# Staging of the kept PSUM sums for the final residual add and RMSNorm at the end of the dense expert phase

A Trainium2 kernel in Tile, reviewed for correctness before it was run.

## The reference

~~~python
import math
import jax, jax.numpy as jnp
from jax import lax
import numpy as np
D_MODEL = 1024
BATCH = 1
SEQ = 1024
DEPTH = 1
CHUNK = 64
MIX_WIDTH = D_MODEL
ATT_WIDTH = MIX_WIDTH // 2
GMLP_WIDTH = MIX_WIDTH - ATT_WIDTH
ATT_HEAD_DIM = 64
ATT_VDIM = 2 * ATT_HEAD_DIM
ATT_HEADS = ATT_WIDTH // ATT_VDIM
Q_BLOCK = 128
GMLP_BLOCK = 128
GMLP_GROUPS = 4
GMLP_GROUP_DIM = GMLP_WIDTH // GMLP_GROUPS
IN_WIDTH = 3 * ATT_WIDTH + 2 * GMLP_WIDTH
PEER_HEADS = 8
PEER_KEYS = 128
PEER_EXPERTS = PEER_KEYS * PEER_KEYS
PEER_TOPK = 16
PEER_QDIM = 256
PEER_HALF = PEER_QDIM // 2
PEER_TOKEN_BLOCK = 128
EPS = 1e-6
kernel_name = 'hybrid_diffattn_gmlp_peer_block'
def rmsnorm(x, g):
    xf = x.astype(jnp.float32)
    y = xf * lax.rsqrt(jnp.mean(xf * xf, axis=-1, keepdims=True) + EPS)
    return (y * g.astype(jnp.float32)).astype(x.dtype)
def alibi_slopes(n):
    return 2.0 ** (-8.0 * jnp.arange(1, n + 1, dtype=jnp.float32) / n)
def diff_attention(q, k, v, lam, slopes):
    B, S = q.shape[0], q.shape[1]
    nb = S // Q_BLOCK
    k_pos = jnp.arange(S)
    qb = (q * (ATT_HEAD_DIM ** -0.5)).reshape(B, nb, Q_BLOCK, ATT_HEADS, 2, ATT_HEAD_DIM)
    qb = qb.transpose(1, 0, 2, 3, 4, 5)
    def block(args):
        q_blk, i = args
        q_pos = i * Q_BLOCK + jnp.arange(Q_BLOCK)
        allowed = (k_pos[None, :] // CHUNK) <= (q_pos[:, None] // CHUNK)
        dist = jnp.abs(q_pos[:, None] - k_pos[None, :]).astype(jnp.float32)
        bias = -slopes[:, None, None] * dist[None]
        s = jnp.einsum('bqhmd,bkhmd->bhmqk', q_blk, k).astype(jnp.float32)
        s = jnp.where(allowed, s + bias[None, :, None], -jnp.inf)
        p = jax.nn.softmax(s, axis=-1)
        a = p[:, :, 0] - lam * p[:, :, 1]
        return jnp.einsum('bhqk,bkhe->bqhe', a.astype(v.dtype), v)
    o = lax.map(block, (qb, jnp.arange(nb)))
    return o.transpose(1, 0, 2, 3, 4).reshape(B, S, ATT_HEADS, ATT_VDIM)
def spatial_gating(u, gv, w_s, b_s, g_v, g_out):
    B, S = u.shape[0], u.shape[1]
    nc = S // GMLP_BLOCK
    shp = (B, nc, GMLP_BLOCK, GMLP_GROUPS, GMLP_GROUP_DIM)
    gshp = (GMLP_GROUPS, GMLP_GROUP_DIM)
    gv = rmsnorm(gv.reshape(shp), g_v.reshape(gshp))
    mask = jnp.tril(jnp.ones((GMLP_BLOCK, GMLP_BLOCK), dtype=bool))
    w = jnp.where(mask[None], w_s, jnp.zeros_like(w_s))
    gate = jnp.einsum('gts,bnsgc->bntgc', w.astype(gv.dtype), gv) + b_s.T[None, None, :, :, None]
    y = rmsnorm(u.reshape(shp) * gate, g_out.reshape(gshp))
    return y.reshape(B, S, GMLP_WIDTH)
def peer(xn, w_q, sub_keys, w_u, w_v):
    B, S, D = xn.shape
    T = B * S
    xt = xn.reshape(T // PEER_TOKEN_BLOCK, PEER_TOKEN_BLOCK, D)
    K = PEER_TOPK
    def block(xb):
        q = (xb @ w_q).reshape(PEER_TOKEN_BLOCK, PEER_HEADS, 2, PEER_HALF)
        s = jnp.einsum('thpd,hpnd->thpn', q, sub_keys).astype(jnp.float32)
        vals, idx = lax.top_k(s, K)
        cand = vals[:, :, 0, :, None] + vals[:, :, 1, None, :]
        best, flat = lax.top_k(cand.reshape(PEER_TOKEN_BLOCK, PEER_HEADS, K * K), K)
        i1 = jnp.take_along_axis(idx[:, :, 0], flat // K, axis=-1)
        i2 = jnp.take_along_axis(idx[:, :, 1], flat % K, axis=-1)
        expert = i1 * PEER_KEYS + i2
        g = jax.nn.softmax(best, axis=-1)
        h = jnp.einsum('thkd,td->thk', w_u[expert], xb)
        a = (g * jax.nn.gelu(h.astype(jnp.float32))).astype(xb.dtype)
        return jnp.einsum('thk,thkd->td', a, w_v[expert])
    return lax.map(block, xt).reshape(B, S, D)
def setup_inputs(seed: int = 0) -> dict:
    key = jax.random.key(seed)
    ks = jax.random.split(key, 20)
    f32 = jnp.float32
    nrm = lambda k, shp, sc: jax.random.normal(k, shp, f32) * sc
    return {
        'x': nrm(ks[0], (BATCH, SEQ, D_MODEL), 1.0),
        'w_in': nrm(ks[1], (DEPTH, D_MODEL, IN_WIDTH), D_MODEL ** -0.5),
        'lam_q1': nrm(ks[2], (DEPTH, ATT_HEAD_DIM), 0.1),
        'lam_k1': nrm(ks[3], (DEPTH, ATT_HEAD_DIM), 0.1),
        'lam_q2': nrm(ks[4], (DEPTH, ATT_HEAD_DIM), 0.1),
        'lam_k2': nrm(ks[5], (DEPTH, ATT_HEAD_DIM), 0.1),
        'g_subln': 1.0 + nrm(ks[6], (DEPTH, ATT_VDIM), 0.02),
        'w_s': nrm(ks[7], (DEPTH, GMLP_GROUPS, GMLP_BLOCK, GMLP_BLOCK), GMLP_BLOCK ** -0.5),
        'b_s': 1.0 + nrm(ks[8], (DEPTH, GMLP_GROUPS, GMLP_BLOCK), 0.02),
        'g_gv': 1.0 + nrm(ks[9], (DEPTH, GMLP_WIDTH), 0.02),
        'g_gout': 1.0 + nrm(ks[10], (DEPTH, GMLP_WIDTH), 0.02),
        'w_out': nrm(ks[11], (DEPTH, MIX_WIDTH, D_MODEL), MIX_WIDTH ** -0.5),
        'g_mix': 1.0 + nrm(ks[12], (DEPTH, D_MODEL), 0.02),
        'g_ffn': 1.0 + nrm(ks[13], (DEPTH, D_MODEL), 0.02),
        'peer_wq': nrm(ks[14], (DEPTH, D_MODEL, PEER_HEADS * PEER_QDIM), D_MODEL ** -0.5),
        'peer_keys': nrm(ks[15], (DEPTH, PEER_HEADS, 2, PEER_KEYS, PEER_HALF), PEER_HALF ** -0.5),
        'peer_wu': nrm(ks[16], (DEPTH, PEER_EXPERTS, D_MODEL), D_MODEL ** -0.5),
        'peer_wv': nrm(ks[17], (DEPTH, PEER_EXPERTS, D_MODEL), PEER_HEADS ** -0.5),
        'g_final': 1.0 + nrm(ks[18], (D_MODEL,), 0.02),
    }
def reference(x, w_in, lam_q1, lam_k1, lam_q2, lam_k2, g_subln, w_s, b_s, g_gv, g_gout,
              w_out, g_mix, g_ffn, peer_wq, peer_keys, peer_wu, peer_wv, g_final):
    B, S, _ = x.shape
    slopes = alibi_slopes(ATT_HEADS)
    splits = [ATT_WIDTH, 2 * ATT_WIDTH, 3 * ATT_WIDTH, 3 * ATT_WIDTH + GMLP_WIDTH]
    for l in range(DEPTH):
        h = rmsnorm(x, g_mix[l])
        p = h @ w_in[l]
        q, k, v, u, gv = jnp.split(p, splits, axis=-1)
        q = q.reshape(B, S, ATT_HEADS, 2, ATT_HEAD_DIM)
        k = k.reshape(B, S, ATT_HEADS, 2, ATT_HEAD_DIM)
        v = v.reshape(B, S, ATT_HEADS, ATT_VDIM)
        lam_init = 0.8 - 0.6 * math.exp(-0.3 * l)
        lam = (jnp.exp(jnp.sum(lam_q1[l] * lam_k1[l]).astype(jnp.float32))
               - jnp.exp(jnp.sum(lam_q2[l] * lam_k2[l]).astype(jnp.float32)) + lam_init)
        o = diff_attention(q, k, v, lam, slopes)
        o = rmsnorm(o, g_subln[l]) * (1.0 - lam_init)
        y = spatial_gating(jax.nn.gelu(u), jax.nn.gelu(gv), w_s[l], b_s[l], g_gv[l], g_gout[l])
        mix = jnp.concatenate([o.reshape(B, S, ATT_WIDTH), y], axis=-1)
        x = x + mix @ w_out[l]
        x = x + peer(rmsnorm(x, g_ffn[l]), peer_wq[l], peer_keys[l], peer_wu[l], peer_wv[l])
    return rmsnorm(x, g_final)
_drawn_inputs = setup_inputs
def setup_inputs(seed=0):
    import zlib
    import numpy as np
    out = dict(_drawn_inputs(seed))
    spreads = {}
    factors = {'g_subln': 10.582,
     'b_s': 26.703,
     'g_gv': 21.018,
     'g_gout': 8.636,
     'g_ffn': 8.732,
     'g_final': 8.42}
    for name, (base, spread) in spreads.items():
        noise = np.random.default_rng([zlib.crc32(name.encode()), seed]).standard_normal(out[name].shape)
        drawn = base * np.exp(spread * noise) if base else spread * noise
        out[name] = __import__('jax').numpy.asarray(drawn.astype(out[name].dtype))
    for name, factor in factors.items():
        out[name] = (out[name] * factor).astype(out[name].dtype)
    return out
~~~

## The kernel before

This version deadlocked:

~~~text
DeadlockException: Deadlock detected!
Tile dx4_18492 (needed by I-18493, InstDMACopy from kernel.py::684) is waiting for a slot of tag 'vl' of pool 'd1' (bufs=1); all of that tag's slots are held by dx2_18480.
If the tiles on a line above must be live at the same time, raise bufs= for their tag or give some of them another tag.
  line 741, in kernel: with _tile.TileContext(nc, **TCK) as tc:
~~~

Parts that the change does not touch are left out, as marked.

~~~python
from contextlib import ExitStack
import concourse.bass as bass
import concourse.tile as tile
from concourse import mybir
from concourse.masks import make_identity
F32 = mybir.dt.float32
F32R = mybir.dt.float32r
BF16 = mybir.dt.bfloat16
I32 = mybir.dt.int32
U32 = mybir.dt.uint32
AF = mybir.ActivationFunctionType
ALU = mybir.AluOpType
AX = mybir.AxisListType
PSUM = bass.MemoryType.PSUM
DRAM = bass.MemoryType.DRAM
P = 128
D = 1024
NT = 1024
NB = NT // P
DC = D // P
HD = 64
NH = 4
PH = 8
K = 16
NPAIR = PH * K
EPS = 1e-6
SLOPES = [2.0 ** (-8.0 * (h + 1) / NH) for h in range(NH)]
LAM_INIT = 0.2
NEG = -1e30
PASSES = [[0, 1], [2, 3], [4, 5], [6, 7]]
PW = 2
GATHER = [0, 1, 6, 7]
DENSE = [2, 3, 4, 5]
ND = len(DENSE)
TD = ND * P
TB = 16
NTB = TD // TB
GRP = 4
KEPT = 6
FRONT_POOL = 1.0
WS = 3
# ... lines 42 to 44 left out
PLAN = "A0:34 A0:01g2 B0 Y0 D0 S0 X T0 u0 A1:34201 A2:20134 M1 B1 Y1 D1 S1 A3:01234 B2 M2 T1 Y2 M3 D2 B3 S2 T2 G1 Y3 Z G2 D3 S3 T3"
SEQ = "d u1 v0 v1 u6 v6 u7 v7"
GAT = 5
GAT2 = 3
X4 = 2
UG = {3: 3, 4: 2}
WP = 3
MIXED = "v1 u6 v6 u7 v7"
OH2 = "d"
OH1 = "da"
TCK = dict(schedule_with_timeline_sim=True)
def peer_block(tc, d):
    nc = tc.nc
    dve, act, pe, pool, sp = nc.vector, nc.scalar, nc.tensor, nc.gpsimd, nc.sync
    with ExitStack() as ctx:
        E = ctx.enter_context
        cp = E(tc.tile_pool(name="consts", bufs=1))
        dram = E(tc.tile_pool(name="scratch", bufs=1, space=DRAM))
        smg = E(tc.tile_pool(name="smallg", bufs=2))
        gat = E(tc.tile_pool(name="gather", bufs=GAT))
        gxn = E(tc.tile_pool(name="gxn", bufs=1))
        sel = E(tc.tile_pool(name="sel", bufs=6))
        def col(pool_, name, n):
            t = pool_.tile([P, n], F32, name="c_" + name)
            sp.dma_start(t, d[name])
            return t
        def row(pool_, name, n):
            t = pool_.tile([P, n], F32, name="r_" + name)
            sp.dma_start(t, d[name].partition_broadcast(P))
            return t
        ident = cp.tile([P, P], F32, name="ident")
# ... lines 76 to 78 left out
        def lo_eng(kind, share):
            n = lo_n[kind] = lo_n.get(kind, 0) + 1
            return pool if int(n * share) != int((n - 1) * share) else dve
        def rsqrt(ms, n, inv, name, sm):
            v = sm.tile([P, 8], F32, name=name + "_v", tag="rs_v")[:, :n]
            y = sm.tile([P, 8], F32, name=name + "_y", tag="rs_y")[:, :n]
            t = sm.tile([P, 8], F32, name=name + "_t", tag="rs_t")[:, :n]
# ... lines 86 to 93 left out
        def transpose_split(src, sc, hi, lo, i, pp, tag, name, qs=(0, 1)):
            ts_ = slice(i * P, (i + 1) * P)
            for n, q in enumerate(qs):
                pt = pp.tile([P, 512], F32, name=f"{name}p{q}", tag=tag)
# ... lines 98 to 107 left out
        x1_d = [dram.tile([P, D], F32, name=f"x1_{b}") for b in range(NB)]
        gd = dram.tile([P, NTB, P, TB], F32, name="gd")
        sel_t = {}
        rs2_t = {}
        def front():
            fs = ExitStack()
            E2 = fs.enter_context
            accp = E2(tc.tile_pool(name="accp", bufs=4, space=PSUM))
            smp = E2(tc.tile_pool(name="smp", bufs=3, space=PSUM))
            vpsp = E2(tc.tile_pool(name="vpsp", bufs=1, space=PSUM))
            kv = E2(tc.tile_pool(name="kv", bufs=1))
            sm = E2(tc.tile_pool(name="small", bufs=4))
            tpool = E2(tc.tile_pool(name="tp", bufs=2))
            wp = E2(tc.tile_pool(name="wp", bufs=WP))
            f1 = E2(tc.tile_pool(name="f1", bufs=1))
            f2 = E2(tc.tile_pool(name="f2", bufs=2))
            f4 = E2(tc.tile_pool(name="f4", bufs=X4))
# ... lines 125 to 129 left out
            wsT = kv.tile([P, 4, P], F32, name="wsT")
# ... lines 131 to 133 left out
            wo_sc = kv.tile([P, DC], F32, name="wo_sc")
            dve.tensor_scalar(wo_sc[:, 0:4], gsub[:, 0:1].to_broadcast([P, 4]), 1.0 - LAM_INIT, None, ALU.mult)
            dve.tensor_copy(wo_sc[:, 4:8], ggout)
            base_i = gat.tile([P, NT], I32, name="base_i", tag="gat")
            base = kv.tile([P, NT], F32, name="base")
# ... lines 139 to 142 left out
            io_i = kv.tile([P, K], I32, name="io_i")
            iota16 = kv.tile([P, K], BF16, name="iota16")
            pool.iota(io_i, pattern=[[1, K]], base=0, channel_multiplier=0)
            dve.tensor_copy(iota16, io_i)
            lamv = gat.tile([P, 4 * HD], F32, name="lamv", tag="gat")
            sp.dma_start(lamv, d["lam"].partition_broadcast(P))
            lj = kv.tile([P, HD], F32, name="lj")
            ls = kv.tile([P, 2], F32, name="ls")
# ... lines 151 to 153 left out
            le = kv.tile([P, 2], F32, name="le")
            act.activation(le, ls, AF.Exp)
            neglam = kv.tile([P, 1], F32, name="neglam")
            dve.scalar_tensor_tensor(neglam, le[:, 1:2], -LAM_INIT, le[:, 0:1], op0=ALU.add, op1=ALU.subtract)
            att = ExitStack()
            a1 = att.enter_context(tc.tile_pool(name="a1", bufs=1))
            a2 = att.enter_context(tc.tile_pool(name="a2", bufs=2))
            a4 = att.enter_context(tc.tile_pool(name="a4", bufs=4))
            kT = a1.tile([P, NH, NT], F32, name="kT")
            vv = [a1.tile([P, 512], F32, name=f"v{b}") for b in range(NB)]
            wss = ExitStack()
            ws = wss.enter_context(tc.tile_pool(name="ws", bufs=WS))
            wsl = wss.enter_context(tc.tile_pool(name="wsl", bufs=1))
            S = {}
            def split_w(src, name):
                hi = ws.tile([P, 512], F32R, name=name + "h", tag="wh")
                lo = ws.tile([P, 512], F32R, name=name + "l", tag="wl")
# ... lines 171 to 173 left out
            def pieces(src, name, whole):
                for q in range(DC // 2):
                    wr = wp.tile([P, 2, 512], F32, name=f"{name}_{q}", tag="wraw")
                    sp.dma_start(wr, src(q))
                    for j in range(2):
                        w = wr[:, j, :]
                        yield (q * 2 + j, (w, None) if whole else split_w(w, f"{name}_{q}_{j}"))
            def mm(ps, s_, m_, first, last, **kw):
                ops = [(0, 0)] if s_[1] is None else [(0, 0), (0, 1), (1, 0)]
                for n, (i, j) in enumerate(ops):
                    pe.matmul(ps, s_[i], m_[j], start=first and n == 0, stop=last and n == len(ops) - 1, **kw)
            def pair(name, stage):
                if stage[1] != "0":
                    return tpool.tile([P, DC, PW * P], F32, name=name, tag="t"), None
                return [q.tile([P, DC, PW * P], F32R, name=name + x, tag="t") for q, x in ((tpool, "h"), (wsl, "l"))]
            def cut(T, *ix):
                return [t if t is None else t[ix] for t in T]
            def at(i):
                return slice(i * P, (i + 1) * P)
            def project(T, src, name, blocks):
                ps = [accp.tile([P, 512], F32, name=f"{name}_{b}", tag="acc") for b in blocks]
# ... lines 195 to 198 left out
            def rms4(srcs, name, scale=None):
                n = 4 * len(srcs)
                m4 = sm.tile([P, 8], F32, name=name + "m", tag="m4")[:, :n]
                jk = f2.tile([P, D], BF16, name=name + "j", tag="jk", bufs=1)
                for g in range(n):
                    gs = slice(g % 4 * P, (g % 4 + 1) * P)
                    act.activation(jk[:, gs], srcs[g // 4][:, gs], AF.Square, accum_out=m4[:, g:g + 1],
                                   scale=1.0 if scale is None else scale[:, g:g + 1])
                return rsqrt(m4, n, 1.0 / P, name, sm)
            def gmlp(p, pp=smp, tag="smp"):
                bl = PASSES[p]
                r4 = rms4([S[4, b] for b in bl], f"rg{p}")
                for i, b in enumerate(bl):
# ... lines 212 to 216 left out
                    pg = pp.tile([P, 512], F32, name=f"pg{b}", tag=tag)
# ... lines 218 to 229 left out
            def norm_x(p):
                xT = pair(f"xT{p}", f"A{p}")
                xt = {}
                ms = sm.tile([P, PW], F32, name=f"ms_{p}", tag="ms")
                for i, b in enumerate(PASSES[p]):
                    xt[b] = f4.tile([P, D], F32, name=f"x_{b}", tag="x4k")
                    sp.dma_start(xt[b], d["x"][b * P:(b + 1) * P, :])
                    jk = f2.tile([P, D], BF16, name=f"jk_{b}", tag="jk", bufs=1)
                    act.activation(jk, xt[b], AF.Square, accum_out=ms[:, i:i + 1])
                r = rsqrt(ms, PW, 1.0 / D, f"rx{p}", sm)
                for i, b in enumerate(PASSES[p]):
                    act.activation(xt[b], xt[b], AF.Copy, scale=r[:, i:i + 1])
                    transpose_split(xt[b], gmix, xT[0], xT[1], i, accp, "acc", f"xT{b}")
                return xT
            def stage_a(p, order):
# ... lines 245 to 250 left out
                def natural(c):
                    ps = project(xT, lambda q: d["w_in"][:, q * 2:q * 2 + 2, c * 512:(c + 1) * 512], f"wi{p}_{c}", blocks)
                    for i, b in enumerate(blocks):
                        if c == 2:
                            act.activation(vv[b], ps[i], AF.Copy)
                        else:
                            t = a2.tile([P, 512], F32, name=f"ug{c}_{b}", tag=f"ug{c}", bufs=UG[c])
                            act.activation(t, ps[i], AF.Gelu_apprx_tanh)
                            S[c, b] = t
                def transposed(c):
                    ps = [accp.tile([P, 512], F32, name=f"qk{p}_{c}_{i}", tag="acc") for i in range(2)]
# ... lines 262 to 267 left out
                    if c == 0:
                        S["q", p] = a2.tile([P, NH, PW * P], F32, name=f"qT{p}", tag="qT")
                        for h in range(NH):
                            act.activation(S["q", p][:, h, :nt], ps[h // 2][:, (h % 2) * nt:(h % 2) * nt + nt], AF.Copy,
                                           scale=HD ** -0.5 / SLOPES[h])
                    else:
                        for h in range(0, NH, 2):
                            act.activation(kT[:, h:h + 2, t0:t0 + nt],
                                           ps[h // 2][:, :2 * nt].rearrange("p (a b) -> p a b", a=2), AF.Copy)
                for c in order:
                    if c == "g":
                        gmlp(p, accp, "acc")
                    elif c in "01":
                        transposed(int(c))
                    else:
                        natural(int(c))
            def stage_b(p):
# ... lines 285 to 289 left out
                def scores(b, h):
                    L = (b + 1) * P
                    bi = blocks.index(b)
                    z = sm.tile([P, 2], F32, name=f"z{b}_{h}", tag="z")
                    pm = []
                    for m in range(2):
                        t = a4.tile([P, NT], F32, name=f"t{b}_{h}_{m}", tag="t")
                        nm = sm.tile([P, 2], F32, name=f"nm{b}_{h}_{m}", tag="nm")
                        nq = (L + 511) // 512
                        for q in range(nq):
                            l0, l1 = q * 512, min(L, q * 512 + 512)
                            s_ps = smp.tile([P, 512], F32, name=f"s{b}_{h}_{m}_{q}", tag="smp")
                            pe.matmul(s_ps[:, :l1 - l0], S["q", p][m * HD:(m + 1) * HD, h, bi * P:(bi + 1) * P],
                                      kT[m * HD:(m + 1) * HD, h, l0:l1], start=True, stop=True)
                            dve.tensor_tensor_reduce(t[:, l0:l1], s_ps[:, :l1 - l0],
# ... lines 305 to 311 left out
                def values(b, h):
                    L = (b + 1) * P
                    pm, z = pend.pop((b, h))
                    if h == 0:
                        mix[b] = a2.tile([P, 512], F32, name=f"mix{b}", tag="mo")
                        S["iz", b] = sm.tile([P, NH], F32, name=f"iz{b}", tag="iz")
                        S["o", b] = smp.tile([P, 512], F32, name=f"ops{b}", tag="smp")
                    iz, o_ps = S["iz", b], S["o", b]
                    cz = sm.tile([P, 1], F32, name=f"cz{b}_{h}", tag="cz")
# ... lines 321 to 324 left out
                    for k0 in range(0, b + 1, 4):
                        kn = min(4, b + 1 - k0)
                        pt = smp.tile([P, 512], F32, name=f"at{b}_{h}_{k0}", tag="smp")
                        for j in range(kn):
                            pe.transpose(pt[:, j * P:(j + 1) * P], pm[0][:, (k0 + j) * P:(k0 + j + 1) * P], ident)
                        aT = a2.tile([P, 512], F32, name=f"aT{b}_{h}_{k0}", tag="aT")
# ... lines 331 to 334 left out
                    if h == NH - 1:
                        r4 = rms4([o_ps], f"ro{b}", iz)
                        f = sm.tile([P, NH], F32, name=f"fo{b}", tag="fo")
# ... lines 338 to 352 left out
            def stage_d(p):
                blocks = PASSES[p]
                x1 = {b: f4.tile([P, D], F32, name=f"x1_{b}", tag="x4k") for b in blocks}
# ... lines 356 to 363 left out
                ms = sm.tile([P, PW], F32, name=f"ms2_{p}", tag="ms")
                for i, b in enumerate(blocks):
                    sp.dma_start(x1_d[b], x1[b])
                    jk = f2.tile([P, D], BF16, name=f"jk2_{b}", tag="jk", bufs=1)
                    act.activation(jk, x1[b], AF.Square, accum_out=ms[:, i:i + 1])
                rs2 = sel.tile([P, PW], F32, name=f"rs2_{p}", tag="rs2")
                dve.tensor_copy(rs2, rsqrt(ms, PW, 1.0 / D, f"rf{p}", sm))
                for i, b in enumerate(blocks):
                    rs2_t[b] = rs2[:, i:i + 1]
                    act.activation(x1[b], x1[b], AF.Copy, scale=rs2_t[b])
                    pp, tag = (accp, "acc") if p == len(PASSES) - 1 else (smp, "smp")
                    transpose_split(x1[b], gffn, sT[0], sT[1], i, pp, tag, f"sT{b}")
                S["sT", p] = sT
            def stage_s(p):
                blocks = PASSES[p]
                for b in blocks:
                    vi = f2.tile([P, 2, PH, 2, K], F32, name=f"vi{b}", tag="vi")
                    S["vi", b] = (vi[:, 0], vi[:, 1].bitcast(U32))
                T = S["sT", p]
                nt = len(blocks) * P
                def query(c):
                    kt = f2.tile([P, 4, P], F32, name=f"kt{p}_{c}", tag="kt")
                    sp.dma_start(kt, d["keys"][:, c * 4:(c + 1) * 4, :])
                    ps = [accp.tile([P, 512], F32, name=f"pq{p}_{c}_{i}", tag="acc") for i in range(2)]
# ... lines 388 to 392 left out
                    qT = f2.tile([P, 4, PW * P], F32, name=f"sq{p}_{c}", tag="sq")
# ... lines 394 to 396 left out
                def top(c, kt, qT):
                    for i, b in enumerate(blocks):
                        vals, idxs = S["vi", b]
                        ps = accp.tile([P, 512], F32, name=f"ss{b}_{c}", tag="acc")
                        for q in range(4):
                            pe.matmul(ps[:, q * P:(q + 1) * P], qT[:, q, at(i)], kt[:, q, :], start=True, stop=True)
                        for q in range(4):
# ... lines 404 to 406 left out
                            rep = sm.tile([P, P], F32, name=f"rep{b}_{c}_{q}", tag="rep", bufs=2)
# ... lines 408 to 411 left out
                            dve.max_index(i_[:, 8:16], v_[:, 8:16], rep)
                last = None
                for c in range(4):
                    cur = c, *query(c)
                    if last:
                        top(*last)
                    last = cur
                top(*last)
            def select(b):
                vals, idxs = S["vi", b]
                n = NPAIR
                v1, v2 = vals[:, :, 0, :], vals[:, :, 1, :]
                cand = f1.tile([P, PH, 64], F32, name=f"cand{b}", tag="cand")
# ... lines 425 to 431 left out
                best = f1.tile([P, PH, K], F32, name=f"best{b}", tag="best")
                pos = f1.tile([P, PH, K], U32, name=f"pos{b}", tag="pos")
                for h in range(PH):
# ... lines 435 to 437 left out
                    rep = sm.tile([P, P], F32, name=f"rc{b}_{h}", tag="rep", bufs=2)[:, :64]
# ... lines 439 to 441 left out
                pf, ii, jj, t, m56 = [f1.tile([P, n], BF16, name=f"{x}{b}", tag=x) for x in ("pf", "ii", "jj", "tt", "m56")]
# ... lines 443 to 454 left out
                idb = f1.tile([P, PH, 2, K], BF16, name=f"idb{b}", tag="idb")
                dve.tensor_copy(idb, idxs)
                got = []
                for w, (nm, src) in enumerate((("i", ii), ("j", jj))):
                    oh = f1.tile([P, PH, K, K], BF16, name=f"oh{nm}{b}", tag="oh")
# ... lines 460 to 463 left out
                    if w == 0:
                        r = sel.tile([P, n], F32, name=f"ri{b}", tag="ri")
                    elif b in DENSE:
                        r = sel.tile([P, n], F32, name=f"rj{b}", tag="rj", bufs=ND)
                    else:
                        r = f1.tile([P, n], F32, name=f"rj{b}", tag="rjg")
# ... lines 470 to 473 left out
                g = sel.tile([P, n], F32, name=f"g{b}", tag="g")
# ... lines 475 to 477 left out
                zs = sm.tile([P, PH], F32, name=f"zs{b}", tag="zs")
                dve.tensor_reduce(zs, g3, axis=AX.X, op=ALU.add)
                dve.reciprocal(zs, zs)
                dve.tensor_tensor(g3, g3, zs.unsqueeze(2).to_broadcast([P, PH, K]), ALU.mult)
                if b in GATHER:
                    dve.scalar_tensor_tensor(got[0], got[0], 128.0, got[1], op0=ALU.mult, op1=ALU.add)
                sel_t[b] = (got[0], got[1], g)
            def stage_t(p):
                for b in PASSES[p]:
                    select(b)
            steps = {"B": stage_b, "D": stage_d, "S": stage_s, "T": stage_t, "M": gmlp, "Y": stage_y}
            for w in PLAN.split():
                if w == "X":
                    wss.close()
                elif w == "Z":
                    att.close()
                elif w == "G1":
                    gates(G1B, vpsp, "vps", G1)
                elif w == "G2":
                    gates([b for b in DENSE if b not in G1B], smp, "smp", G2)
                elif w[0] in "uv":
                    (gather_u if w[0] == "u" else gather_v)(int(w[1:]))
                elif w[0] == "A":
                    stage_a(int(w[1]), w[3:])
                else:
                    steps[w[0]](int(w[1]))
            fs.close()
        def gates(blocks, pp, tag, bufs):
            gs = ExitStack()
            g1 = gs.enter_context(tc.tile_pool(name="g1", bufs=1))
            io_i = g1.tile([P, P], I32, name="dio")
            iota = g1.tile([P, P], F32, name="iota")
            pool.iota(io_i, pattern=[[1, P]], base=0, channel_multiplier=0)
            dve.tensor_copy(iota, io_i)
            for b in blocks:
                bi = DENSE.index(b)
                gT = g1.tile([P, 4, P], F32, name=f"gT{b}", tag="gT", bufs=bufs["gt"])
                for k_, s_ in enumerate(sel_t[b]):
                    pt = pp.tile([P, 512], F32, name=f"gt{b}_{k_}", tag=tag)
                    pe.transpose(pt[:, 0:P], s_, ident)
                    act.activation(gT[:, k_, :], pt[:, 0:P], AF.Copy)
                dve.tensor_scalar(gT[:, 3, :], gT[:, 2, :], -1.0, None, ALU.mult)
                for c in range(P // TB):
                    ci = bi * (P // TB) + c
                    st = g1.tile([P, P, TB], F32, name=f"st{ci}", tag="st", bufs=bufs["st"])
                    for t0 in range(0, TB, 4):
                        t_ = c * TB + t0
                        oh2 = g1.tile([P, 4, P], F32, name=f"oh2_{ci}_{t0}", tag="oh2", bufs=bufs["o2"])
                        oh1 = g1.tile([P, 4, P], F32, name=f"oh1_{ci}_{t0}", tag="oh1", bufs=bufs["o1"])
                        i4 = gT[:, 1, t_:t_ + 4].unsqueeze(2).to_broadcast([P, 4, P])
                        o4 = iota.unsqueeze(1).to_broadcast([P, 4, P])
                        n4 = (ci * TB + t0) // 4
                        e2 = OH2[n4 % len(OH2)]
                        if e2 == "d":
                            dve.tensor_tensor(oh2, i4, o4, ALU.is_equal)
                        elif e2 == "q":
                            pool.tensor_tensor(oh2, i4, o4, ALU.subtract)
                            dve.tensor_scalar(oh2, oh2, 0.0, None, ALU.is_equal)
                        else:
                            if e2 == "p":
                                pool.tensor_tensor(oh2, i4, o4, ALU.subtract)
                                act.activation(oh2, oh2, AF.Abs)
                            else:
                                for j in range(4):
                                    act.activation(oh2[:, j, :], iota, AF.Abs, scale=-1.0, bias=gT[:, 1, t_ + j:t_ + j + 1])
                            act.activation(oh2, oh2, AF.Relu, scale=-1.0, bias=1.0)
                        for j in range(4):
                            if OH1[(n4 * 4 + j) % len(OH1)] == "d":
                                dve.tensor_scalar(oh1[:, j, :], iota, gT[:, 0, t_ + j:t_ + j + 1],
                                                  gT[:, 2, t_ + j:t_ + j + 1], ALU.is_equal, ALU.mult)
                            else:
                                act.activation(oh1[:, j, :], iota, AF.Abs, scale=-1.0, bias=gT[:, 0, t_ + j:t_ + j + 1])
                                act.activation(oh1[:, j, :], oh1[:, j, :], AF.Relu, scale=gT[:, 3, t_ + j:t_ + j + 1],
                                               bias=gT[:, 2, t_ + j:t_ + j + 1])
                        pg = pp.tile([P, 512], F32, name=f"pgg{ci}_{t0}", tag=tag)
                        for j in range(4):
                            pe.matmul(pg[:, j * P:(j + 1) * P], oh2[:, j, :], oh1[:, j, :], start=True, stop=True)
                        act.activation(st[:, :, t0:t0 + 4], pg.rearrange("p (t i) -> p i t", t=4), AF.Copy)
                    sp.dma_start(gd[:, ci], st)
            gs.close()
        ring = [0]
        def fetch(b, src, ix, nm):
            k_ = ring[0] % (GAT + GAT2)
            ring[0] += 1
            if f"{src[2]}{b}" in MIXED and k_ >= GAT:
                t = gat2.tile([P, D], F32, name=f"{nm}", tag="gat2")
            else:
                t = gat.tile([P, D], F32, name=f"{nm}", tag="gat")
            pool.indirect_dma_start(out=t, out_offset=None, in_=d[src],
                                    in_offset=bass.IndirectOffsetOnAxis(ap=ix, axis=0))
            return t
        G = {}
        def gather_u(b):
            n = NPAIR
            ef, _, g = sel_t[b]
            idx = gxn.tile([P, n], I32, name=f"idx{b}", tag="idx", bufs=2)
            dve.tensor_copy(idx, ef)
            xn = gxn.tile([P, D], F32, name=f"xn{b}", tag="xn")
            x1 = gat.tile([P, D], F32, name=f"gx1{b}", tag="gat")
            pool.dma_start(x1, x1_d[b])
            gr = gat.tile([P, D], F32, name=f"gr{b}", tag="gat")
            pool.dma_start(gr, d["g_ffn_row"].partition_broadcast(P))
            dve.scalar_tensor_tensor(xn, x1, rs2_t[b], gr, op0=ALU.mult, op1=ALU.mult)
            h = gxn.tile([P, n], F32, name=f"h{b}", tag="h")
            for j in range(n):
                t = fetch(b, "w_u", idx[:, j:j + 1], f"u{b}_{j}")
                dve.tensor_tensor_reduce(t, t, xn, 1.0, 0.0, ALU.mult, ALU.add, h[:, j:j + 1])
            a = gxn.tile([P, n], F32, name=f"a{b}", tag="a")
            act.activation(a, h, AF.Gelu_apprx_tanh)
            dve.tensor_tensor(a, a, g, ALU.mult)
            G[b] = a, idx
        def gather_v(b):
            n = NPAIR
            a, idx = G[b]
            y = gxn.tile([P, D], F32, name=f"y{b}", tag="xn")
            pool.dma_start(y, x1_d[b])
            for j in range(n):
                t = fetch(b, "w_v", idx[:, j:j + 1], f"v{b}_{j}")
                dve.scalar_tensor_tensor(y, t, a[:, j:j + 1], y, op0=ALU.mult, op1=ALU.add)
            ms = smg.tile([P, 2], F32, name=f"msg_{b}", tag="msg")
            jk = gxn.tile([P, D], BF16, name=f"jk3_{b}", tag="jk", bufs=1)
            act.activation(jk, y, AF.Square, accum_out=ms[:, 0:1])
            r = rsqrt(ms[:, 0:1], 1, 1.0 / D, f"rl{b}", smg)
            gf = gat.tile([P, D], F32, name=f"gf{b}", tag="gat")
            pool.dma_start(gf, d["g_final"].partition_broadcast(P))
            dve.scalar_tensor_tensor(y, y, r, gf, op0=ALU.mult, op1=ALU.mult)
            sp.dma_start(d["out"][b * P:(b + 1) * P, :], y)
        def dense():
            fs = ExitStack()
            E2 = fs.enter_context
            hop = E2(tc.tile_pool(name="hop", bufs=2, space=PSUM, reuse_waits="tile"))
            yps = E2(tc.tile_pool(name="yps", bufs=1, space=PSUM, reuse_waits="tile"))
            d1 = E2(tc.tile_pool(name="d1", bufs=1, reuse_waits="tile"))
            d2 = E2(tc.tile_pool(name="d2", bufs=2, reuse_waits="tile"))
            dA = E2(tc.tile_pool(name="dA", bufs=GRP, reuse_waits="tile"))
            smd = E2(tc.tile_pool(name="smalld", bufs=2))
            xh = d1.tile([P, DC, TD], F32R, name="xh")
            xl = d1.tile([P, DC, TD], F32R, name="xl")
            for i, b in enumerate(DENSE):
                xs = d2.tile([P, D], F32, name=f"dxs{b}", tag="ur")
                sp.dma_start(xs, x1_d[b])
                act.activation(xs, xs, AF.Copy, scale=rs2_t[b])
                transpose_split(xs, gffn, xh, xl, i, hop, "ho", f"dT{b}")
            outs = [(bi, hf) for bi in range(ND) for hf in range(2)]
            stay, turn = outs[:KEPT], outs[KEPT:]
            acc = {}
            for b in sorted({DENSE[o[0]] for o in turn}):
                acc[b] = d1.tile([P, D], F32, name=f"dacc{b}")
                sp.dma_start(acc[b], x1_d[b])
            kept = {o: yps.tile([P, 512], F32, name=f"y{o[0]}_{o[1]}") for o in stay}
            NG = P // GRP
            def product(ps, o, e, av, first, last):
                ah, al, vh, vl = av
                bs, hs = slice(o[0] * P, (o[0] + 1) * P), slice(o[1] * 512, (o[1] + 1) * 512)
                pe.matmul(ps, ah[:, bs], vh[:, hs], start=first, stop=False, skip_group_check=True)
                pe.matmul(ps, ah[:, bs], vl[:, hs], start=False, stop=False, skip_group_check=True)
                pe.matmul(ps, al[:, bs], vh[:, hs], start=False, stop=last, skip_group_check=True)
            for gi in range(NG):
                if gi % 2 == 0:
                    gg = d2.tile([P, NTB, 2 * GRP, TB], F32, name=f"gg{gi}", tag="gg")
                    sp.dma_start(gg, gd[:, :, gi * GRP:(gi + 2) * GRP, :])
                vh = d1.tile([P, GRP, D], F32R, name=f"vh{gi}", tag="vh")
                vl = d1.tile([P, GRP, D], F32R, name=f"vl{gi}", tag="vl")
                av = []
                for k_ in range(GRP):
                    e = gi * GRP + k_
                    ur = d2.tile([P, D], F32, name=f"ur{e}", tag="ur")
                    sp.dma_start(ur, d["w_uT"][e])
                    uh = d2.tile([P, D], F32R, name=f"uh{e}", tag="uh")
                    ul = d2.tile([P, D], F32R, name=f"ul{e}", tag="ul")
                    act.activation(uh, ur, AF.Copy)
                    dve.tensor_tensor(ul, ur, uh, ALU.subtract)
                    hp = hop.tile([P, 512], F32, name=f"hp{e}", tag="ho")
                    for dc in range(DC):
                        ds_ = slice(dc * P, (dc + 1) * P)
                        pe.matmul(hp[:, :TD], uh[:, ds_], xh[:, dc, :], start=(dc == 0), stop=False)
                        pe.matmul(hp[:, :TD], uh[:, ds_], xl[:, dc, :], start=False, stop=False)
                        pe.matmul(hp[:, :TD], ul[:, ds_], xh[:, dc, :], start=False, stop=(dc == DC - 1))
                    ga = d2.tile([P, NTB, TB], F32, name=f"ga{e}", tag="ga")
                    gf = ga.rearrange("p a b -> p (a b)")
                    act.activation(gf, hp[:, :TD], AF.Gelu_apprx_tanh)
                    dve.tensor_tensor(ga, ga, gg[:, :, gi % 2 * GRP + k_, :], ALU.mult)
                    a_h = dA.tile([P, TD], F32R, name=f"ah{e}", tag="ah")
                    a_l = dA.tile([P, TD], F32R, name=f"al{e}", tag="al")
                    act.activation(a_h, gf, AF.Copy)
                    dve.tensor_tensor(a_l, gf, a_h, ALU.subtract)
                    vr = d2.tile([P, D], F32, name=f"vr{e}", tag="vr")
                    sp.dma_start(vr, d["w_v"][e * P:(e + 1) * P, :])
                    act.activation(vh[:, k_, :], vr, AF.Copy)
                    dve.tensor_tensor(vl[:, k_, :], vr, vh[:, k_, :], ALU.subtract)
                    av.append((a_h, a_l, vh[:, k_, :], vl[:, k_, :]))
                for k_ in range(GRP):
                    for o in stay:
                        product(kept[o], o, gi * GRP + k_, av[k_], gi + k_ == 0, gi == NG - 1 and k_ == GRP - 1)
                for o in turn:
                    op = hop.tile([P, 512], F32, name=f"op{gi}_{o[0]}_{o[1]}", tag="ho")
                    for k_ in range(GRP):
                        product(op, o, gi * GRP + k_, av[k_], k_ == 0, k_ == GRP - 1)
                    y = acc[DENSE[o[0]]][:, o[1] * 512:(o[1] + 1) * 512]
                    dve.tensor_tensor(y, y, op, ALU.add)
            gfin = d2.tile([P, D], F32, name="gfin", tag="ur")
            sp.dma_start(gfin, d["g_final"].partition_broadcast(P))
            ms = smd.tile([P, ND], F32, name="ms3", tag="ms")
            for bi, b in enumerate(DENSE):
                if b not in acc:
                    acc[b] = d1.tile([P, D], F32, name=f"dx{b}", tag="vh" if bi % 2 else "vl")
                    sp.dma_start(acc[b], x1_d[b])
                for hf in range(2):
                    if (bi, hf) in kept:
                        y = acc[b][:, hf * 512:(hf + 1) * 512]
                        dve.tensor_tensor(y, y, kept[bi, hf], ALU.add)
                jk = d2.tile([P, D], BF16, name=f"jk3_{b}", tag="ga")
                act.activation(jk, acc[b], AF.Square, accum_out=ms[:, bi:bi + 1])
            r = rsqrt(ms, ND, 1.0 / D, "rl", smd)
            for bi, b in enumerate(DENSE):
                dve.scalar_tensor_tensor(acc[b], acc[b], r[:, bi:bi + 1], gfin, op0=ALU.mult, op1=ALU.mult)
                sp.dma_start(d["out"][b * P:(b + 1) * P, :], acc[b])
            fs.close()
        front()
        gat2 = E(tc.tile_pool(name="gather2", bufs=GAT2))
        for w in SEQ.split():
            if w == "d":
                dense()
            else:
                (gather_u if w[0] == "u" else gather_v)(int(w[1:]))
def _layouts(inputs):
    import numpy as np
    c = np.ascontiguousarray
    def chunked(a):
        return c(a.reshape(-1, P, a.shape[-1]).transpose(1, 0, 2))
    i = {k: np.asarray(v) for k, v in inputs.items()}
    r = {}
    r["x"] = c(i["x"].reshape(NT, D))
    r["w_in"] = chunked(i["w_in"][0])
    r["w_out"] = chunked(i["w_out"][0])
    r["g_mix"] = c(i["g_mix"][0].reshape(DC, P).T)
    r["g_ffn"] = c(i["g_ffn"][0].reshape(DC, P).T)
    r["g_ffn_row"] = c(i["g_ffn"][0])
    r["g_final"] = c(i["g_final"])
    r["g_gv"] = c(i["g_gv"][0])
    r["g_subln"] = c(i["g_subln"][0].reshape(P, 1))
    r["g_gout"] = c(i["g_gout"][0].reshape(4, P).T)
    r["b_s"] = c(i["b_s"][0].T)
    r["lam"] = np.concatenate([i["lam_q1"][0], i["lam_k1"][0], i["lam_q2"][0], i["lam_k2"][0]])
    r["w_s"] = c(i["w_s"][0].transpose(2, 0, 1))
    r["w_q"] = chunked(i["peer_wq"][0])
    r["keys"] = c(i["peer_keys"][0].reshape(16, P, P).transpose(2, 0, 1))
    r["w_u"] = c(i["peer_wu"][0])
    r["w_v"] = c(i["peer_wv"][0])
    r["w_uT"] = c(i["peer_wu"][0].reshape(P, P, DC, P).transpose(0, 3, 2, 1).reshape(P, P, D))
    return r
def kernel(**inputs):
    import numpy as _np
    import concourse.bacc as _bacc
    import concourse.tile as _tile
    from concourse import mybir as _mybir
    from concourse.bass_utils import run_bass_kernel_spmd as _run
    nc = _bacc.Bacc("TRN2", target_bir_lowering=False, num_devices=1)
    arrays, d = {}, {}
    for name, a in _layouts(inputs).items():
        arrays[f"in_{name}_dram"] = a
        d[name] = nc.dram_tensor(f"in_{name}_dram", a.shape, _mybir.dt.from_np(a.dtype), kind="ExternalInput").ap()
    d["out"] = nc.dram_tensor("out_0_dram", (NT, D), _mybir.dt.from_np(_np.dtype("float32")), kind="ExternalOutput").ap()
    with _tile.TileContext(nc, **TCK) as tc:
        peer_block(tc, d)
    r = _run(nc, [arrays], core_ids=[0])
    return r.results[0]["out_0_dram"].reshape(1, NT, D)
~~~

## The change

The dense phase keeps six of its eight output halves in PSUM for the whole expert loop, so at the end three token blocks need an SBUF tile holding their residual rows before the sums are added. The change takes one tile of the `vh` tag, whose slot is free once the last value matrices are consumed, and gives each block one 1024-column row of it. The rest of the tail is unchanged: add the kept sums, square and reduce, scale by the reciprocal root mean square and `g_final`, and store.

~~~diff
--- before.py
+++ after.py
@@ -677,11 +677,12 @@
                     dve.tensor_tensor(y, y, op, ALU.add)
             gfin = d2.tile([P, D], F32, name="gfin", tag="ur")
             sp.dma_start(gfin, d["g_final"].partition_broadcast(P))
             ms = smd.tile([P, ND], F32, name="ms3", tag="ms")
+            last = d1.tile([P, GRP, D], F32, name="last", tag="vh")
             for bi, b in enumerate(DENSE):
                 if b not in acc:
-                    acc[b] = d1.tile([P, D], F32, name=f"dx{b}", tag="vh" if bi % 2 else "vl")
+                    acc[b] = last[:, bi, :]
                     sp.dma_start(acc[b], x1_d[b])
                 for hf in range(2):
                     if (bi, hf) in kept:
                         y = acc[b][:, hf * 512:(hf + 1) * 512]
~~~

## The check

The check is the build for the chip, then a run in the instruction-level simulator with its race detector on. The run must end, and the outputs must be finite and agree with the reference within bounds. The ways it can end:

A. it passes
B. a data race: two accesses to the same memory (SBUF, PSUM or DRAM) that nothing orders, a PSUM bank conflict among them
C. a semaphore race: a wait that different increments can meet, or an increment or clear that is not ordered with a wait and can change what the wait sees
D. deadlock or hang: instructions wait on each other for ever, whether the build finds the cycle, the simulator stops, or the run times out
E. NaN or inf turns up in an output or on the way
F. wrong values: finite, but they differ from the reference by more than the check allows
G. a read of memory that was never written or still holds another tile's data, or an access out of bounds
H. the build refuses the kernel: no space, an operand or instruction that the hardware rules do not allow, or a check of the builder such as low-precision accumulation
I. the chip stops the program with an error

## The review, before the run

**Slots of the new tile.** `outs` has eight entries. `KEPT = 6` leaves `turn` as (3,0) and (3,1), so only block 5 has a `dacc` tile. The tail therefore needs residual tiles for blocks 2, 3 and 4, at `bi` 0, 1 and 2.

The old code mapped these to `vl`, `vh`, `vl` with one slot each. All three must live until `r = rsqrt(ms, ND, ...)`, which reads every column of `ms`, so the third could never get a slot.

`last = d1.tile([P, GRP, D], F32, name="last", tag="vh")` is now the only tail request on `vh`, and `vl` gets none. Its predecessor is `vh31`, which is freed by the final `product` matmuls and by the subtraction that reads `vh[:, k_, :]`. Neither depends on the tail, so there is no cycle.

**Other waits that could still deadlock.**
- `gfin` takes one of two `ur` slots, after the `ur` tiles of the loop are consumed.
- `jk` takes `ga` slots, two deep, and each is freed by its own activation.
- The gather chain has `a` at one slot. `a1` waits for `v0` to finish with `a0`. `v0` needs the `xn` slot, which `u1` frees after its reductions without needing `a1`, so the chain resolves.
- `idx` is two deep. The `xn` order xn0, xn1, y0, y1, xn6 and onwards is serial.
- The earlier report named only `dx4`, and `dx2` already held `vl`. The front and the expert loop had therefore been scheduled.

**Shape and bounds.** `last` is 4 × 1024 × 4 B = 16 KiB per partition, equal to the `vh` tile, so the pool does not grow. `bi` reaches 2 in the new branch. Row 3 is neither written nor read, because block 5 uses `dacc5`. `last[:, bi, :]` is a `[P, D]` view, and the later `acc[b][:, hf * 512:(hf + 1) * 512]` slices it the way `product` slices `vh[:, k_, :]`.

**Ordering on the shared slot.** Three DMAs on the SP queue write disjoint rows. The first must wait for the release of `vh31`. Even if only that one carries the wait, the later ones issue behind it on the same sequencer. This is the place that deserves the least trust, since one slot is now filled by several DMAs under `reuse_waits="tile"`. The loop already fills `vh` in four slices under the same setting, through ACT.

After the load, each row is read and rewritten by the DVE add, read by the ACT square, scaled by DVE and read by the store. All are tracked tile accesses.

**PSUM.** `hop` has 2 banks and `yps` has 6, which makes 8. Each `kept` tile is a full bank of 512 fp32. Per the Trainium skill's PSUM page, `first_mm` clears a whole bank's written bits over the quadrants written. No other accumulation group shares a kept bank, so its sum survives. `start` fires only at `gi + k_ == 0`. DVE reads `kept` only after the group's last matmul.

**dtype.** `last` is F32 in a slot that held F32R, and no matmul reads it, so no rounded-input rule applies.

**Space.** Dense pools come to about 152 KiB, `gather` 20, `gather2` 12, and `gxn` plus `sel` about 17. With constants this is close to, but under, the roughly 208 KiB that the skill's SBUF page gives as usable. The sizes are the same as in the version that reached scheduling.

**Values.** Each block gets x1 plus its two halves exactly once. Blocks 2 to 4 add `kept`. Block 5 accumulated `op` into `dacc5` in the loop, and `(bi, hf) in kept` skips it. All four columns of `ms` are written. `gelu` matches the tanh form, and the three-product split keeps the matmuls accurate.

**Gather routing.** `MIXED` does not contain "u0", so `gat2` is never referenced before it is opened.

Chances: A 0.88, B 0.02, C 0.01, D 0.03, E 0.01, F 0.03, G 0.01, H 0.01, I 0.00.

Forecast: A

## The result

The version passed the check. It also gave the right result on a Trainium2 chip.

## Why

**What failed before.** `outs` lists (0,0), (0,1), up to (3,1), and `KEPT = 6` leaves only (3,0) and (3,1) in `turn`. `acc` therefore holds only block `DENSE[3] = 5` when the tail starts. Blocks 2, 3 and 4 each need a tile.

The old line chose `tag="vh" if bi % 2 else "vl"`, so block 2 asked for `vl`, block 3 for `vh` and block 4 for `vl`. Pool `d1` has one buffer for each tag.

In code order `dx2` comes first and `dx4` two passes of the `bi` loop later. `dx2` is last used in the second loop, by `dve.scalar_tensor_tensor(acc[b], acc[b], r[:, bi:bi + 1], ...)` and the store. That loop needs `r = rsqrt(ms, ND, ...)`, which needs all four columns of `ms`, and column 2 is written from `dx4`. So `dx4` waited for the slot of `dx2`, and the last use of `dx2` waited for the sum of squares of `dx4`. The tool report names this pair.

**Why the new tile breaks the cycle.** `last = d1.tile([P, GRP, D], F32, name="last", tag="vh")` is one request for one slot. Three blocks live at once is now a matter of rows inside one tile.

The earlier holder of that slot is the last `vh` of the expert loop. `NG = P // GRP` is 32, so it is the one for `gi` 31. Its readers are the subtraction into `vl` and the `product` matmuls, none of which needs anything from the tail. No other tail tile asks for `vh` or `vl`.

**Bounds.** `acc[b] = last[:, bi, :]` uses the position in `DENSE`, 0 to 2 here, inside a dimension of `GRP = 4`. Indexing with `b` would have reached row 4, outside the tile (not run). Row 3 is never written and never read, since block 5 has its own `dacc` tile.

**Order on the reused bytes.** Three loads, `sp.dma_start(acc[b], x1_d[b])`, fill a slot that PE and DVE have just read as `vh`. Tile makes the first write of `last` wait for the release of the old tile. The add, the square, the scaling and the store are accesses Tile tracks. The race detector reported nothing.

**The kept sums.** `hop` takes two banks and `yps` six, which is all eight. Each kept tile is a full bank, and its `start` is set only where `gi + k_ == 0`. A start flag on every `gi` would have discarded the earlier partial sums (not run). DVE reads a kept bank only after the matmul of the last `gi` and `k_`.

**Another slip that would deadlock.** Creating `last` inside the `bi` loop would make a second tile of tag `vh` wait for the first, which must live until the second loop. That is the old cycle again (not run).

**What decides, and what stays open.** The two versions differ only in these lines, one stopped at the build on `dx4`, and the other passed. That pins down the deadlock and its cure.

The earlier version was never simulated, so races, values and uninitialised reads rest on the single passing version alone. Whether each of the three loads carries its own wait, or the later two rely on issue order behind the first, is not shown. Nor is the effect on run time.

## On a chip

A simulator pass leaves open the PSUM state that a kernel inherits on a chip: the Trainium skill's page "PSUM — Partial Sum Buffer" says that data and written bits persist from the kernel before. The code guards against it by setting `start` on the first matmul of each accumulation group whose matmuls are printed here, and the chip run reported for this version gave the right result; how it would fare after other kernels is not shown.

## The review in hindsight

The forecast was right. The deciding step was the lifetime argument: "All three must live until `r = rsqrt(ms, ND, ...)`, which reads every column of `ms`", followed by the count that `last` "is now the only tail request on `vh`, and `vl` gets none". Those two statements explain the old failure and reduce the new code to one slot request. The review's next step, that the readers of `vh31` do not depend on the tail, shows that the slot comes free.

One step is stronger for the expert loop than for the front. From the report naming only `dx4`, and from `dx2` already holding `vl`, the review concluded that "The front and the expert loop had therefore been scheduled." For the expert loop the second fact carries it: `dx2` could take the single `vl` slot only after the release of the last `vl` of the loop, which the `product` matmuls of `gi` 31 read. For the whole of the front the report is less direct, since it lists who was stuck, not everything that had finished. The gather chain behind `dense()` was rightly traced on its own, and the passing build settled it.

The fallback that later loads "issue behind it on the same sequencer" was left as a possibility, and the run does not show whether it was needed.

## What to carry to other kernels

When a loop allocates tiles that a second loop uses again after a reduction over all of them, count how many are live at that reduction and compare it with the `bufs` of each tag. Alternating between two single-slot tags covers two live tiles, and a third deadlocks. One larger tile with a row for each item leaves a single slot request, but then check that the row index runs within the tile's dimension and that the slot's earlier holder can be released without anything from the new code.
